# A change to a kernel

A Trainium2 kernel in raw Bass. Each change is traced through the code before it is run; then its result is given, and at the end why.

## The inputs

From the reference program:

~~~python
D_MODEL = 1024
BATCH = 1
SEQ = 512
DEPTH = 2
HEAD_DIM = 64
ATTN_W = D_MODEL // 2
N_Q_HEADS = ATTN_W // HEAD_DIM
N_KV_HEADS = N_Q_HEADS // 4
GQA_GROUP = N_Q_HEADS // N_KV_HEADS
KV_W = N_KV_HEADS * HEAD_DIM
CONV_W = D_MODEL // 4
CONV_HEADS = CONV_W // HEAD_DIM
CONV_K = 3
FFT_W = D_MODEL // 4
FFT_GROUP_DIM = 64
FFT_GROUPS = FFT_W // FFT_GROUP_DIM
MIX_W = ATTN_W + CONV_W + FFT_W
IN_SIZES = (ATTN_W, KV_W, KV_W, ATTN_W, CONV_W, CONV_W, CONV_W, CONV_W, FFT_W, FFT_W)
IN_W = sum(IN_SIZES)
GRID_W = 64
ROPE_THETA = 10000.0
ROPE_HALF = HEAD_DIM // 2
Q_BLOCK = 128
RMS_EPS = 1e-6
LN_EPS = 1e-5
DEEPNORM_ALPHA = (2 * DEPTH) ** 0.25
DEEPNORM_BETA = (8 * DEPTH) ** -0.25
ADA_SCALE = 0.1
N_EVEN = (DEPTH + 1) // 2
N_ODD = DEPTH // 2
D_FF = 2816
FFN_RES = 0.5
NORM_EPS = 1e-6
CHUNK = 64
CONV_W_2 = 4
GLA_HEADS = 4
GLA_DK = 64
GLA_DV = 128
GLA_LORA = 16
GLA_GATE_NORM = 16.0
GLA_QK = GLA_HEADS * GLA_DK
GLA_V = GLA_HEADS * GLA_DV
GDN_HEADS = 4
GDN_DK = 128
def setup_inputs(seed=0):
    out = dict(first_inputs(seed))
    for name, value in second_inputs(seed + 1).items():
        if name != "x":
            out[name + "_2"] = value
    return out
def setup_inputs(seed=0):
    import zlib
    import numpy as np
    out = dict(_drawn_inputs(seed))
    spreads = {}
    factors = {'b_ada': 4.133,
     'q_gain': 8.0,
     'k_gain': 8.0,
     'rwkv_a0_2': 3.509,
     'rwkv_k_k_2': 12.143,
     'rwkv_ln_w_2': 2.96,
     'rwkv_ln_b_2': 6.693,
     'lru_ba_2': 64.0,
     'lru_bx_2': 45.066,
     'lru_conv_b_2': 3.206}
    for name, (base, spread) in spreads.items():
        noise = np.random.default_rng([zlib.crc32(name.encode()), seed]).standard_normal(out[name].shape)
        drawn = base * np.exp(spread * noise) if base else spread * noise
        out[name] = __import__('jax').numpy.asarray(drawn.astype(out[name].dtype))
    for name, factor in factors.items():
        out[name] = (out[name] * factor).astype(out[name].dtype)
    return out
~~~

## The kernel

This version passes the check below. Parts that the changes do not touch are left out, as marked.

~~~python
from contextlib import ExitStack
import numpy as np
import concourse.bass as bass
from concourse import mybir
F32 = mybir.dt.float32
F32R = mybir.dt.float32r
ALU = mybir.AluOpType
ACT = mybir.ActivationFunctionType
AX_X = mybir.AxisListType.X
P = 128
D = 1024
T = 512
KT = D // P
TT = T // P
DEPTH = 2
ALPHA = (2 * DEPTH) ** 0.25
CH = 64
NCH = T // CH
D_FF = 2816
FT = D_FF // P
HALVES = (12, 10)
SLOTS = 4
SPLIT = 4
RING_BANKS = 6
LEAD = 3
UNIT = KT * P
LEVELS = 6
DECAY = float(np.exp(-0.5))
GA0, GC0, GF0, K0, Q0, V0, FU0, N_FIRST = 0, 4, 6, 8, 9, 13, 20, 22
CU, CC, CB = (14, 17), (15, 18), (16, 19)
# ... lines 31 to 37 stand in the diff
             *range(DRAW, DRAW + 4), *range(DZ, DZ + 4), *range(GG, GG + 4)]
EVEN_CONV = {**{U_DK + h: (4 + h, DK + h) for h in range(4)}, **{U_DQ + h: (h, DQ + h) for h in range(4)},
             **{U_DV + h: (8 + h, DV + h) for h in range(4)}}
U_SOLVE, U_STATE = 22, 25
GLR_ROW, DA_ROW, DB_ROW = 0, 32, 64
LX0, R0, RK0, RV0, WA0, GL0, N_ODD = 0, 0, 4, 8, 12, 13, 22
U_WA, U_K, U_V, U_GL, U_R, U_LY = 4, 5, 9, 13, 14, 18
SHIFTED = {U_WA: WA0, U_GL: GL0, **{U_K + j: RK0 + j for j in range(4)}, **{U_R + j: R0 + j for j in range(4)},
           **{U_V + j: RV0 + j for j in range(4)}}
STREAM = []
for _l in range(DEPTH):
    STREAM += [(f"first{_l}", N_FIRST, "k"), (f"firstout{_l}", KT, "k")]
for _i in range(DEPTH):
    for _j in range(2):
        for _q, _half in enumerate(HALVES):
            STREAM += [(f"ffn{_i}{_j}{_q}", 2 * _half, "k"), (f"down{_i}{_j}{_q}", 2 * KT, f"d{_q}")]
        if _j == 0:
            STREAM += [(f"mix{_i}", (N_EVEN, N_ODD)[_i % 2], "k"), (f"mixout{_i}", KT, "k")]
UNIT0, _n = {}, 0
for _name, _count, _kind in STREAM:
    UNIT0[_name] = _n
    _n += _count
N_UNITS = _n
IN_ARRAY, _m = {}, {"k": 0, "d0": 0, "d1": 0}
WIDTH = {"k": UNIT, "d0": HALVES[0] // 2 * P, "d1": HALVES[1] // 2 * P}
UNIT_WIDTH = []
for _name, _count, _kind in STREAM:
    IN_ARRAY[_name] = _m[_kind]
    _m[_kind] += _count
    UNIT_WIDTH += [WIDTH[_kind]] * _count
VECS = [("c", 8), ("bada", 48), ("qg", 2), ("kg", 2), ("cw", 12), ("lng", 16), ("lnb", 16),
        ("nw", 96), ("lorab", 2), ("glan", 1), ("gdnconv", 48), ("alog", 4), ("dtb", 4), ("gdnn", 1),
        ("mu", 14), ("w0", 4), ("a0", 4), ("kk", 4), ("ka", 4), ("rk", 4), ("lnw", 4), ("lnbb", 4),
        ("lconv", 16), ("lconvb", 4), ("lba", 4), ("lbx", 4), ("lam", 4),
        ("eps6", 1), ("eps5", 1), ("epsg", 1), ("one", 1)]
VCOL, _n = {}, 0
for _name, _count in VECS:
# ... lines 75 to 91 left out
def step_counter(name, sem, known, seen):
    count = [0]
    def signal(step=None):
# ... lines 95 to 98 left out
        return sem, 1
    def so_far():
        return sem, count[0]
    def done(*step):
        return sem, known.get((name, step if len(step) > 1 else step[0]), 1)
    return signal, so_far, done
def write_program(nc, known, x_in, w_k, w_d0, w_d1, w_shift, w_ada, c_in, vec_in, cst_in, small_in, dft_in, out):
    with ExitStack() as ctx:
        def sb(name, shape, dt=F32):
            return ctx.enter_context(nc.sbuf_tensor(name, shape, dt))
        def sem(name):
            return ctx.enter_context(nc.semaphore(name))
        X = sb("residual", [P, KT, T])
        with nc.sbuf_tensor("work", [P, 48, T], F32) as BIG:
            pass
        HID = sb("hidden", [P, 24, T], F32R)
        sb("outputs", [P, 8, T])
        H = sb("normed", [P, 2 * KT, T], F32R)
        RING = sb("ring", [P, SLOTS, UNIT])
        WH = sb("weights_high", [P, SPLIT, UNIT], F32R)
        WL = sb("weights_low", [P, SPLIT, UNIT], F32R)
        CST = sb("constants", [P, NC])
        VEC = sb("vectors", [P, NV])
        SMALL = sb("small_weights", [P, NS])
        GATE = sb("silu_gate", [P, 4, T])
        RSTD = sb("rstd", [P, 2, T])
        MOD = sb("modulation", [P, 2, 24])
        SHIFT = sb("bias_offset", [P, 2 + KT])
        STAT = sb("softmax_stats", [P, 4, 32])
        LRUV = sb("lru_vectors", [P, 16])
        STATE = sb("state", [P, 4 * P])
        NORM = sb("norm_columns", [P, 12])
        PS = [ctx.enter_context(nc.psum_tensor(f"bank{i}", [P, T], F32)) for i in range(8)]
        w_loaded = [sem(f"w_loaded{i}") for i in range(SLOTS)]
        unit_high = sem("unit_high")
        unit_split = sem("unit_split")
        unit_used = sem("unit_used")
        vectors_in = sem("vectors_in")
        start_in = sem("start_in")
        x_loaded = [sem(f"x_loaded{i}") for i in range(4)]
        shift_in = [sem(f"shift_in{i}") for i in range(4)]
        c_copies_in = sem("c_copies_in")
        c_again_in = sem("c_again_in")
        scale_in = [sem(f"scale_in{u}") for u in range(KT)]
        ada_in = [sem(f"ada_in{i}") for i in range(4)]
        tile_copied = sem("tile_copied")
        consts_in = sem("consts_in")
        dft_in_s = sem("dft_in")
        out_stored = sem("out_stored")
        seen = {}
        pe_signal, pe_so_far, pe_done = step_counter("pe", sem("pe_steps"), known, seen)
        act_signal, act_so_far, act_done = step_counter("act", sem("act_steps"), known, seen)
        dve_signal, dve_so_far, dve_done = step_counter("dve", sem("dve_steps"), known, seen)
        def v(name, j=0):
            return VEC[:, VCOL[name] + j:VCOL[name] + j + 1]
        def cst(name, a=0, b=None):
            c, n = CCOL[name]
            return CST[:, c + a:c + (n if b is None else b)]
        def tile(i):
            return BIG[:, i, :]
        def by_tt(ap):
            return ap.rearrange("p (t c) -> p t c", t=TT)
        def by_chunk(ap):
            return ap.rearrange("p (n c) -> p n c", c=CH)
        def mask4(name):
            return cst(name).unsqueeze(1).broadcast_to([P, TT, P])
        def mask_chunks(name):
            return cst(name + "c").unsqueeze(1).broadcast_to([P, 4, CH])
        def compact(norm):
            return norm[0] in ("post", "pln") or norm == ("ln", 1) or norm[0] == "pre" and norm[1].startswith("mix")
        def col(tt, w=P):
            return slice(tt * w, tt * w + w)
        def loaded(u):
            return w_loaded[u % SLOTS], 16 * (u // SLOTS + 1)
        COUNT = {name: count for name, count, _ in STREAM}
        COPIED, n_copied = {}, 0
        for name, count, _ in STREAM:
            if name.startswith(("first", "mix")):
                COPIED[name] = n_copied
                n_copied += count
        def dense_bank(name, j):
            if name.startswith("firstout"):
                return PS[(1, 2, 3, 4, 5, 0)[j % 6]]
            if name == "mixout1":
                return PS[1 + j % 6]
            if name.startswith("first"):
                return PS[2 + j % 4] if j < FILLING else PS[6 + j % 2]
            if name == "mix1":
                return PS[j if j < RING_BANKS else (j - RING_BANKS) % 4]
            if name == "mixout0":
                return PS[(2, 0, 1, 5, 3, 4, 6, 2)[j]]
            if name == "mix0":
                return PS[j if j < RING_BANKS else (j - RING_BANKS) % 3]
            return PS[(COPIED[name] + j) % RING_BANKS]
        def raw(j):
            return (cst("cos"), cst("sin"))[j % 2]
        def cumulated(j):
            return (tile(12), tile(23), tile(22), cst("sel"))[j]
        def gelu_input(i):
            return (raw(U_LY), raw(U_LY + 1), cst("sel"), tile(12))[i]
        def gelu_square(i):
            return (STATE[:], tile(23))[i % 2]
        def lru_square(j):
            return (tile(26), tile(27), tile(13), STATE[:])[j]
        def probs(p, s):
            return GATE[:, s, :] if p % 2 else tile(22 + s)
        FFN_GROUPS = []
        for q, half in enumerate(HALVES):
            FFN_GROUPS += [("pair", q, p, w) for p in range(half) for w in range(2)]
            FFN_GROUPS += [("down", q, t, 0) for t in range(KT)]
        def ffn_group(kind, q, n, w=0):
            return FFN_GROUPS.index((kind, q, n, w))
        def ffn_bank(*group):
            return PS[ffn_group(*group) % RING_BANKS]
# ... lines 213 to 219 stand in the diff
            return VEC[:, VCOL[name]:VCOL[name] + 4]
        Y_FIRST = [Q0, Q0 + 1, Q0 + 2, Q0 + 3, CU[0], CU[1], FU0, FU0 + 1]
        OUT_ORDER = [4, 5, 0, 1, 2, 6, 7, 3]
        TURNED_BY_FT = [CC[0], CB[0]]
        Y_MIX = [[GV, GV + 1, GV + 2, GV + 3, DQ, DQ + 1, DQ + 2, DQ + 3], [44, 45, 46, 47, 0, 1, 2, 3]]
        GSQ = [tile(25), tile(26), tile(27), cst("sel")]
        def gla_state(j, c):
            return tile(28 + 2 * j + (c - 1) // 4)[:, col((c - 1) % 4)]
        GC_ROWS, FADE = [cst("cos"), cst("sin")], [cst("sel"), STATE[:]]
        LOWER, SCORE, STATE_KEPT = [tile(28), tile(29)], [tile(30), tile(31)], tile(27)
        DXS, DXT = [tile(25), tile(26)], [cst("cos"), cst("sin")]
        DNT, DNXS = [tile(9), tile(10)], [cst("sel"), STATE[:]]
        def small(i, n=16):
            return RSTD[:, 0, 32 + 16 * i:32 + 16 * i + n]
        C_A, C_E, C_BETA, C_G, C_GC, C_TOLAST, C_EGC, C_KDEC, C_KLEN, C_D, C_QLEN, C_LAST, C_GSD, C_GRSTD, C_RATE, C_FADE = (
            0, 1, 2, 3, 4, 5, 6, 7, 8, 9, 10, 11, 13, 14, 15, 16)
        C_KSQ, C_MS, C_SD, C_RSTD = 17, 18, 19, 20
        ROW_BANK = [PS[7], PS[5], PS[7], PS[4]]
        def by_tt_head(ap):
            return ap.rearrange("p (t h) -> p t h", t=TT)
        def two_tts(g, ap):
            return ap[:, 8 * g:8 * g + 8].unsqueeze(2).broadcast_to([P, 8, CH])
        def dhead(tt, h):
            return col(4 * (tt % 2) + h, CH)
        LORA_BANKS = ((4, 5), (4, 5), (6, 7), (4, 5))
        KEYED = [tile(i) for i in (32, 33, 34, 35)]
        Z = [tile(40), tile(41), cst("sin"), cst("sel")]
        XS, XT = [tile(12), tile(22)], [tile(23), cst("cos")]
        NT, NXS = [GATE[:, 0, :], GATE[:, 1, :]], [GATE[:, 2, :], GATE[:, 3, :]]
        TOKENS = ((8, 8), (28, 36), (4, 18), (24, 24))
        TOKEN_ORDER = (range(4), (1, 2, 3, 0))
        KEPT, ONE_LESS_KA = MOD[:, 0, :], MOD[:, 1, :]
        def by_head(ap):
            return ap.rearrange("p (h c) -> p h c", c=CH)
        def mask_heads(name):
            return cst(name + "c").unsqueeze(1).broadcast_to([P, 8, CH])
# ... lines 256 to 261 left out
        def _(sp):
# ... lines 263 to 270 left out
                if u >= SLOTS:
                    sp.wait_ge(unit_split, u - SLOTS + 1)
                sp.dma_start(RING[:, u % SLOTS:u % SLOTS + 1, 0:WIDTH[kind]],
                             views[kind][:, at:at + 1, :]).then_inc(w_loaded[u % SLOTS], 16)
            def shift_load(i):
                sp.dma_start(BIG[:, 32 + 4 * i:36 + 4 * i, :], w_shift[:, 4 * i:4 * i + 4, :]).then_inc(shift_in[i], 16)
            def scale_loads(a, b):
                for u in range(a, b):
                    sp.dma_start(scale_chunk(u), w_ada[0][:, 2 * u:2 * u + 2, :]).then_inc(scale_in[u], 16)
            sp.wait_ge(x_loaded[1], 16)
            shift_load(0)
            load(0, "k", 0)
            shift_load(1)
            load(1, "k", 1)
            sp.dma_start(BIG[:, 22:24, :], c_in).then_inc(c_copies_in, 16)
            load(2, "k", 2)
            scale_loads(0, 1)
            shift_load(2)
            scale_loads(1, 3)
            shift_load(3)
            scale_loads(3, KT)
            load(LEAD, "k", LEAD)
            sp.dma_start(CST[:, early:NC], cst_in[:, early:NC]).then_inc(consts_in, 16)
            sp.dma_start(SMALL[:], small_in).then_inc(consts_in, 16)
            for name, count, kind in STREAM:
                for j in range(count):
                    if UNIT0[name] + j >= SLOTS:
                        load(UNIT0[name] + j, kind, IN_ARRAY[name] + j)
            for k in range(KT):
                sp.wait_ge(*dve_done("x", "11", k))
                sp.dma_start(out[:, k, :], X[:, k, :]).then_inc(out_stored, 16)
            sp.wait_ge(out_stored, 16 * KT)
        @block.gpsimd
        def _(pool):
            pool.wait_ge(w_loaded[SLOTS - 1], 16)
            def modulation_loads(a, b):
# ... lines 307 to 324 stand in the diff
            def mm(o, lhsT, rhs, start=True, stop=True):
                return pe.matmul(o, lhsT, rhs, start=start, stop=stop, skip_group_check=True)
            def step(ins, *name):
                ins.then_inc(*pe_signal(name if len(name) > 1 else name[0]))
            def drain(ins):
                ins.then_inc(*pe_signal())
                pe.wait_ge(*pe_so_far())
            def shift_rows(side):
                for k in range(KT):
                    if k % 4 == 0:
                        pe.wait_ge(shift_in[2 * side + k // 4], 16)
                    ins = mm(PS[side][0:1, :], v("c", k), tile(32 + KT * side + k), start=(k == 0), stop=(k == KT - 1))
                step(ins, "modrow", side)
            def shift_columns(side):
                pe.wait_ge(*act_done("modrow", side))
                for u in range(4):
                    ins = mm(PS[7][:, 4 * side + u:4 * side + u + 1], GATE[0:1, 2 + side, col(u)], v("one")[0:1])
                step(ins, "mod", side)
            def product(o, wh, wl, h, low, start, stop):
                mm(o, wh, h, start=start, stop=False)
                mm(o, wh, low, start=False, stop=False)
                return mm(o, wl, h, start=False, stop=stop)
            def unit_product(u, o, hs, ls, at, n, count, midway=None):
                wh, wl = WH[:, u % SPLIT, :], WL[:, u % SPLIT, :]
                for k in range(n):
                    x = at + k
                    if midway and k == 4:
                        midway()
                    ins = product(o, wh[:, col(k)], wl[:, col(k)], hs(x), ls(x), x == 0, x == count - 1)
                ins.then_inc(unit_used, 1)
            def leading_units(u0, banks, name):
                for j in range(LEAD):
                    pe.wait_ge(unit_split, u0 + j + 1)
                for k in range(KT):
                    pe.wait_ge(*act_done("t", name, k))
                    for j in range(LEAD):
# ... lines 361 to 455 left out
            def first_block(l):
                name = f"first{l}"
# ... lines 458 to 496 left out
                def scores(p):
# ... lines 498 to 503 left out
                    if p >= 6 and p % 4 == 2:
                        pe.wait_ge(*dve_done("yattn", l, t - 1))
# ... lines 506 to 518 left out
                def values(t):
# ... lines 520 to 526 left out
                    step(ins, "attn", l, t)
# ... lines 528 to 608 left out
            def ffn(f):
# ... lines 610 to 619 left out
                for q, half in enumerate(HALVES):
                    u0 = UNIT0[f"ffn{f}{q}"]
                    first = 0
                    if q == 0:
                        leading_units(u0, [ffn_bank("pair", 0, j // 2, j % 2)[:] for j in range(LEAD)], f)
                        first = LEAD
                    for j in range(first, 2 * half):
# ... lines 627 to 648 left out
            def even_mixer():
# ... lines 650 to 780 left out
                def key_products():
                    for h in range(4):
                        pe.wait_ge(*act_done("dsilu", h))
                    for tt in range(TT):
# ... lines 785 to 790 left out
                        for c in (2 * tt, 2 * tt + 1):
                            r = CH * (c % 2)
                            for h in range(4):
                                ins = mm(PS[3 + tt][r:r + CH, col(h)].rearrange("p (x c) -> p x c", x=2),
                                         tile(DK + h)[:, col(c, CH)], BIG[:, DK + h:DK + h + 5:4, col(c, CH)])
# ... lines 796 to 1059 left out
            def rwkv():
                def matrices(tt):
                    if tt:
                        pe.wait_ge(*dve_done("rmasked", tt - 1))
                    for bank, left in ((0, 28), (2, 4)):
                        for j in range(4):
                            for c in (2 * tt, 2 * tt + 1):
                                r = CH * (c % 2)
                                for s in range(2):
                                    f = slice(CH * s, CH * s + CH)
                                    ins = mm(PS[bank + s][r:r + CH, col(j)].rearrange("p (x c) -> p x c", x=2),
                                             tile(left + j)[f, col(c, CH)], BIG[f, j:j + 25:24, col(c, CH)])
# ... lines 1072 to 1178 left out
                def group_norm(tt, stage):
                    if stage == 0:
# ... lines 1181 to 1183 left out
                        step(mm(PS[0].rearrange("p (j c) -> p j c", j=4), cst("blk64"), BIG[:, 0:4, col(tt)]), "gmean", tt)
# ... lines 1185 to 1292 left out
        def _(act):
# ... lines 1294 to 1317 left out
                a(tile(k), tile(8 + k), ACT.Square, "sq", ("pln", l), k, chain=False)
            def residual_norm(l):
                norm = ("pln", l)
                shifted_squares(KT - 1, l)
                act.wait_ge(*pe_done("offset", norm))
                a(NORM[:, 0:4], PS[5][:, 0:T:P], ACT.Square, "off", norm, chain=False)
                variance_root(norm)
            def biased(l, k):
                act.wait_ge(*dve_done("xc2", ("ln", l + 1), k))
                a(X[:, k, :], X[:, k, :], ACT.Identity, "x", l, k, bias=v("lnb", 8 * l + k), chain=False)
            def following_norm(l):
                norm = ("ln", l)
                act.wait_ge(*dve_done("lnb"))
                for k in range(KT):
                    act.wait_ge(*dve_done("xn", ("pln", l - 1), k))
                    a(tile(k), X[:, k, :], ACT.Square, "sq", norm, k, bias=SHIFT[:, 2 + k:3 + k], chain=False)
                act.wait_ge(*pe_done("mean", norm))
                a(NORM[:, 8:12], PS[0][:, 0:T:P], ACT.Copy, "mean", norm, chain=False)
                a(NORM[:, 0:4], PS[0][:, 0:T:P], ACT.Square, "off", norm, chain=False)
                variance_root(norm)
            def high(u):
                if u >= N_UNITS:
                    return
                act.wait_ge(*loaded(u))
                if u >= SPLIT:
                    act.wait_ge(unit_used, u - SPLIT + 1)
                w = UNIT_WIDTH[u]
                nc.scalar.activation(WH[:, u % SPLIT, 0:w], RING[:, u % SLOTS, 0:w], ACT.Copy).then_inc(unit_high, 1)
            def split_tiles(name, source, after=None):
                for k in range(KT):
                    act.wait_ge(*(after or dve_done("t", name, k)))
                    a(H[:, k, :], source(k), ACT.Copy, "t", name, k, chain=False)
            def project(name, dest=None, scale=None):
                u0, c0 = UNIT0[name], COPIED[name]
                for j in range(COUNT[name]):
                    if dest is not None:
# ... lines 1354 to 1359 stand in the diff
                    if name.startswith("firstout"):
                        l = int(name[8])
                        if j == 4:
                            act.wait_ge(*pe_done("mean4", ("pln", l)))
                            a(tile(18), PS[6][:], ACT.Copy, "mean4", ("pln", l), scale=2.0, chain=False)
                            shifted_squares(0, l)
                            shifted_squares(1, l)
                        elif j == 5:
                            for k in (2, 3, 4):
                                shifted_squares(k, l)
                        elif j == 6:
                            shifted_squares(5, l)
                            shifted_squares(6, l)
                        elif j == 7:
                            root_table()
            def square_of_output(norm, k, source):
                if k == 0:
                    a(GATE[:, 2, :], source, ACT.Square, "osq", norm, 0, chain=False)
                else:
                    if k >= 3:
                        act.wait_ge(*dve_done("total", norm, k - 2))
                    a(GATE[:, k % 2, :], source, ACT.Square, "osq", norm, k, chain=False)
            def pre_norm(name, w, after):
                for k in range(KT):
                    act.wait_ge(*after(k))
                    a(H[:, k, :], X[:, k, :], ACT.Copy, "t", name, k, scale=v("nw", w * 8 + k), chain=False)
                    a(tile(k), X[:, k, :], ACT.Square, "sq", name, k, chain=False)
            def turned(name, t0, n, bank):
                for t in range(n):
                    act.wait_ge(*pe_done("turn", name, t))
                    a(tile(t0 + t), PS[bank + t][:], ACT.Copy, "turn", name, t, chain=False)
            def first_block(l):
                name = f"first{l}"
                u0, c0 = UNIT0[name], COPIED[name]
                def evict(j, func):
                    act.wait_ge(unit_used, u0 + j + 1)
# ... lines 1396 to 1409 left out
                def turned_probs(p, s):
                    act.wait_ge(*pe_done("turned", l, p, s))
                    if p % 4 == 0 and p:
                        act.wait_ge(*pe_done("attn", l, p // 4 - 1))
                    a(BIG[:, 24 + 4 * s:28 + 4 * s, col(p % 4)], by_tt(PS[4 + s][:]), ACT.Copy, "pT", l, p, s, chain=False)
# ... lines 1415 to 1417 left out
                def high_of_output(k):
                    act.wait_ge(*(dve_done("yattn", l, k) if k < 4 else dve_done("conv", l, k - 4) if k < 6 else
# ... lines 1420 to 1481 left out
            def even_mixer():
# ... lines 1483 to 1552 left out
                def solved(c):
                    tt, r = c // 2, slice(CH * (c % 2), CH * (c % 2) + CH)
                    act.wait_ge(*pe_done("dx", c))
                    a(BIG[r, DV:DV + 4, col(tt)], by_tt(PS[4][r, :]), ACT.Copy, "dv", c, chain=False)
                def output(tt):
# ... lines 1558 to 1561 left out
                    a(BIG[:, DQ:DQ + 4, col(tt)], by_tt(PS[6][:]), ACT.Copy, "dsq", tt, chain=False)
# ... lines 1563 to 1744 left out
            def rwkv():
                for tt in range(TT):
# ... lines 1747 to 1753 left out
                    for q in TOKEN_ORDER[tt > 0]:
                        base = TOKENS[q][1]
                        act.wait_ge(*pe_done("rtok", tt, q))
                        a(BIG[:, base:base + 4, col(tt)], by_tt(PS[4 + q][:]), ACT.Copy, "rtok", tt, q, chain=False)
                act.wait_ge(*pe_done("rz", 3))
                a(Z[3], PS[4][:], ACT.Copy, "rz", 3, chain=False)
                def output(tt):
                    act.wait_ge(*pe_done("ryc", 2 * tt + 1))
                    a(BIG[:, 0:4, col(tt)], by_tt(PS[7][:]), ACT.Copy, "ry", tt, chain=False)
                for half in range(2):
# ... lines 1764 to 1769 left out
                    for tt in (2 * half, 2 * half + 1):
                        act.wait_ge(*pe_done("rw", tt))
                        for odd in range(2):
                            a(BIG[:, 24:28, tt * P + CH * odd:tt * P + CH * odd + CH],
# ... lines 1774 to 1779 left out
                def square(tt):
                    act.wait_ge(*dve_done("gcentred", tt))
                    a(by_tt(tile(22)), BIG[:, 0:4, col(tt)], ACT.Square, "gsq", tt, chain=False)
# ... lines 1783 to 1785 left out
                def high_of_output(tt):
                    act.wait_ge(*dve_done("rfinal", tt))
                    if tt < 3:
                        a(H[:, 4:8, col(tt)], BIG[:, 0:4, col(tt)], ACT.Copy, "ty", tt, chain=False)
# ... lines 1790 to 1813 left out
            for l in range(DEPTH):
# ... lines 1815 to 1827 left out
                for k in range(KT):
                    act.wait_ge(*dve_done("t", f"first{l}", k))
                    a(H[:, k, :], tile(8 + k), ACT.Identity, "t", f"first{l}", k, bias=MOD[:, l, k:k + 1], chain=False)
# ... lines 1831 to 1835 left out
            for i in range(DEPTH):
                pre_norm(f"{i}0", 6 * i, lambda k: dve_done("x", "01", k) if i else dve_done("x", "first", 1, k))
# ... lines 1838 to 1854 left out
        def _(dve):
# ... lines 1856 to 1890 left out
            def normed_input(l, after):
                for k in range(KT + 1):
                    if k < KT:
                        d(stt(tile(8 + k), tile(8 + k), MOD[:, l, 8 + k:9 + k], PS[7][:] if l else RSTD[:, 1, :], ALU.mult, ALU.mult),
                          "t", f"first{l}", k, chain=False)
                    if k:
                        dve.wait_ge(*act_done("t", f"first{l}", k - 1))
                        d(stt(H[:, KT + k - 1, :], tile(7 + k), MOD[:, l, k - 1:k], H[:, k - 1, :].bitcast(F32),
                              ALU.add, ALU.subtract), "h", f"first{l}", k - 1, chain=False)
                    if k < KT - 1:
                        after(k + 1)
            def first_norm():
# ... lines 1903 to 1914 left out
                for u in range(KT):
                    ada(1, u)
# ... lines 1917 to 1966 left out
            def last_norm(l):
                for k in range(KT + 2):
# ... lines 1969 to 1972 left out
                    if 0 < k <= KT:
                        dve.wait_ge(*dve_done("xn", ("pln", l), k - 1))
                        d(ve.tensor_scalar(X[:, k - 1, :], X[:, k - 1, :], v("lnb", 8 * l + k - 1), None, ALU.add),
                          "x", "first", l, k - 1, chain=False)
# ... lines 1977 to 1979 left out
            def low_of_normed(name, w, k):
                dve.wait_ge(*act_done("t", name, k))
                d(stt(H[:, KT + k, :], X[:, k, :], v("nw", w * 8 + k), H[:, k, :].bitcast(F32), ALU.mult, ALU.subtract),
                  "h", name, k, chain=False)
            def sum_of_squares(name):
                for n in (4, 2, 1):
                    for k in range(n):
                        dve.wait_ge(*act_done("sq", name, k + n))
                        if n < 4:
                            dve.wait_ge(*dve_done("sums", name, 2 * n + k + n))
                        d(ve.tensor_tensor(tile(k), tile(k), tile(k + n), ALU.add),
                          *(("sum", name) if n == 1 else ("sums", name, n + k)), chain=False)
            def pre_norm(name, w, lows_first):
                sum_of_squares(name)
                for j in range(LEAD):
                    low(lows_first + j + SPLIT)
                reciprocal_std(("pre", name))
                low(lows_first + LEAD + SPLIT)
                if compact(("pre", name)):
                    dve.wait_ge(*act_done("rstd", ("pre", name)))
            def total_of_output(norm, k):
                if 0 < k < KT - 1:
                    dve.wait_ge(*act_done("osq", norm, k))
                    if k > 1:
                        dve.wait_ge(*dve_done("total", norm, k - 1))
                    d(ve.tensor_tensor(GATE[:, 2, :], GATE[:, 2, :], GATE[:, k % 2, :], ALU.add), "total", norm, k,
                      chain=False)
            def post_norm(name, w, factor, last_low, following=None, w2=None):
                reciprocal_std(("post", name))
                low(last_low)
                dve.wait_ge(*pe_done("spread", ("post", name)))
                for k in range(KT + 1):
                    if k < KT:
                        d(stt(tile(24 + k), tile(24 + k), v("nw", w * 8 + k), PS[7][:], ALU.mult, ALU.mult))
                        d(stt(X[:, k, :], tile(24 + k), factor, X[:, k, :], ALU.mult, ALU.add), "x", name, k, chain=False)
                    if k and following:
                        low_of_normed(following, w2, k - 1)
            def ada(q, u):
                l, part = divmod(q, 3)
                dve.wait_ge(*((ada_in[((q - 2) * KT + u) % 4], 16 * (((q - 2) * KT + u) // 4 + 1)) if q > 1 else (scale_in[u], 16)))
                w = scale_chunk(u) if q == 1 else ada_chunk((q - 2) * KT + u)
                d(ve.scalar_tensor_tensor(out=w, in0=w, scalar=v("one"), in1=BIG[:, 22:24, :], op0=ALU.mult, op1=ALU.mult,
                                          accum_out=MOD[:, l, 8 * part + u:8 * part + u + 1]), "ada", q - 1, u,
                  chain=(u == KT - 1))
                if u == KT - 1:
                    m = MOD[:, l, 8 * part:8 * part + 8]
                    d(stt(m, m, 1.0 if part else 0.0, VEC[:, VCOL["bada"] + 8 * q:VCOL["bada"] + 8 * q + 8], ALU.add, ALU.add),
                      chain=(q == 1))
            def shift():
                dve.wait_ge(*pe_done("mod", 1))
                d(ve.tensor_tensor(MOD[:, 0, 0:8], PS[7][:, 0:8], VEC[:, VCOL["bada"]:VCOL["bada"] + 8], ALU.add), "shift0",
                  chain=False)
            def first_block(l):
                name = f"first{l}"
                u0, c0 = UNIT0[name], COPIED[name]
                def normed(i):
                    dve.wait_ge(*act_done("rsd", l, i))
                    r, x = tile(17 + i), tile(ROPED[i])
                    d(ve.reciprocal(r, r))
                    d(stt(x, x, v("qg" if i else "kg", l), r, ALU.mult, ALU.mult), "rn", l, i)
                def roped(i):
                    dve.wait_ge(*pe_done("rot", l, i))
                    r, x = tile(17 + i), tile(ROPED[i])
                    d(ve.tensor_tensor(r, PS[7][:], cst("sin"), ALU.mult), "rotated", l, i, chain=False)
                    d(ve.tensor_tensor(x, x, cst("cos"), ALU.mult))
                    d(ve.tensor_tensor(x, x, r, ALU.add), "rope", l, i)
                for j in range(FILLING):
                    low(u0 + j + SPLIT)
# ... lines 2048 to 2058 stand in the diff
                        normed(j - K0)
                    if 2 <= j - K0 < 7:
                        roped(j - K0 - 2)
                def largest(p, s):
                    w = 2 * p + s
                    d(ve.reduce_max(STAT[:, 0, w:w + 1], PS[2 * (p % 2) + s][:], AX_X))
                    d(ve.tensor_scalar(STAT[:, 1, w:w + 1], STAT[:, 0, w:w + 1], -0.125, None, ALU.mult),
                      "negmax", l, p, s, chain=False)
                def scaled_probs(p, s):
                    w = 2 * p + s
                    dve.wait_ge(*act_done("exp", l, p, s))
                    d(ve.reciprocal(STAT[:, 3, w:w + 1], STAT[:, 2, w:w + 1]))
                    d(ve.tensor_scalar(probs(p, s), probs(p, s), STAT[:, 3, w:w + 1], None, ALU.mult), "probs", l, p, s)
                def gated(t):
                    dve.wait_ge(*pe_done("attn", l, t))
                    d(ve.tensor_tensor(tile(Q0 + t), PS[0][:], tile(GA0 + t), ALU.mult), "yattn", l, t, chain=False)
                def conv(j, part):
                    u, y, w = GATE[:, 3, :], tile(CU[j]), 6 * l + j
                    if part == 0:
                        dve.wait_ge(tile_copied, c0 + CB[j] + 1)
                        d(ve.tensor_tensor(u, tile(CC[j]), tile(CU[j]), ALU.mult))
                        d(ve.tensor_scalar(y, u, v("cw", w + 2), None, ALU.mult))
                    elif part == 1:
                        d(stt(y[:, 1:T], u[:, 0:T - 1], v("cw", w), y[:, 1:T], ALU.mult, ALU.add))
                        d(stt(y[:, 0:T - 1], u[:, 1:T], v("cw", w + 4), y[:, 0:T - 1], ALU.mult, ALU.add))
                    else:
                        d(ve.tensor_tensor(y, y, tile(CB[j]), ALU.mult))
                        d(ve.tensor_tensor(y, y, tile(GC0 + j), ALU.mult), "conv", l, j)
                def folded(j):
                    x, back = tile(FU0 + j)[:, 1:T // 2], tile(FU0 + j)[:, T - 1:T // 2:-1]
                    dve.wait_ge(tile_copied, c0 + FU0 + j + 1)
                    if j == 0:
                        d(ve.memset(GATE[:, 3, 0:T:T // 2], 0.0), chain=False)
                    d(ve.tensor_tensor(difference(j, 1), x, back, ALU.subtract))
                    d(ve.tensor_tensor(x, x, back, ALU.add), "folded", l, j, chain=False)
                for p in range(PAIRS + 1):
                    for s in range(2):
                        if p:
                            scaled_probs(p - 1, s)
                    if p < PAIRS:
                        dve.wait_ge(*pe_done("score", l, p))
                        largest(p, 0)
                        largest(p, 1)
                    if p % 4 == 1 and p > 1:
                        gated(p // 4 - 1)
                    if p == 12:
                        folded(1)
                    if p % 2 == 0 and 2 <= p <= 12:
                        low(u0 + FILLING + p // 2 - 1 + SPLIT)
                    if 3 <= p <= 5:
                        conv(0, p - 3)
                    if 9 <= p <= 11:
                        conv(1, p - 9)
                    if p == 11:
                        folded(0)
                name = f"firstout{l}"
                def low_of_output(k):
                    dve.wait_ge(*act_done("t", name, k))
                    d(ve.tensor_tensor(H[:, KT + k, :], tile(Y_FIRST[k]), H[:, k, :].bitcast(F32), ALU.subtract),
                      "h", name, k, chain=False)
                for k in OUT_ORDER[:2]:
                    low_of_output(k)
                for j in range(2):
                    dve.wait_ge(*pe_done("four", l, j))
                    d(ve.tensor_tensor(tile(Y_FIRST[6 + j]), PS[6 + j][:], tile(GF0 + j), ALU.mult), "four", l, j,
                      chain=False)
# ... lines 2125 to 2130 stand in the diff
                    d(ve.tensor_tensor(tile(8 + k), X[:, k, :], tile(18), ALU.subtract), "xs", norm, k, chain=False)
                def square_sum(k):
                    dve.wait_ge(*act_done("sq", norm, k))
                    d(ve.tensor_tensor(tile(0), tile(0), tile(k), ALU.add), *(("qsum", norm) if k == 5 else ()))
                for k in range(KT):
                    dve.wait_ge(tile_copied, COPIED[f"firstout{l}"] + k + 1)
                    if l and k == 0:
                        dve.wait_ge(*act_done("x", l - 1, KT - 1))
                    d(stt(X[:, k, :], X[:, k, :], ALPHA, tile(24 + k), ALU.mult, ALU.add), "res", l, k)
                    if k == 1:
                        d(ve.tensor_tensor(tile(16), X[:, 0, :], X[:, 1, :], ALU.add))
                    elif 2 <= k <= 3:
                        d(ve.tensor_tensor(tile(16), tile(16), X[:, k, :], ALU.add), *(("rsum4", norm) if k == 3 else ()))
                    elif k == 4:
                        d(ve.tensor_tensor(tile(17), tile(16), X[:, k, :], ALU.add))
                    elif k > 4:
                        d(ve.tensor_tensor(tile(17), tile(17), X[:, k, :], ALU.add), *(("rsum", norm) if k == 7 else ()))
                    if k == 5:
                        d(stt(tile(17), tile(18), -8.0, tile(17), ALU.mult, ALU.add))
                        for i in (2, 3, 4):
                            shifted(i)
                        square_sum(1)
                        square_sum(2)
                    elif k == 6:
                        shifted(5)
                        shifted(6)
                        for i in (3, 4, 5):
                            square_sum(i)
                    if k < 6:
                        low(UNIT0[f"firstout{l}"] + k + SPLIT)
                    if k == 4:
                        dve.wait_ge(*act_done("mean4", norm))
                        shifted(0)
                        shifted(1)
                residual_norm(l)
            def project_scaled(name):
# ... lines 2167 to 2207 left out
            def even_mixer():
# ... lines 2209 to 2325 left out
                def from_values(c):
                    tt, r = c // 2, slice(CH * (c % 2), CH * (c % 2) + CH)
                    dve.wait_ge(*pe_done("dks", c))
                    x = BIG[r, DV:DV + 4, col(tt)]
# ... lines 2330 to 2344 left out
                def delta_gated(tt):
                    dve.wait_ge(*act_done("dsq", tt))
                    dve.wait_ge(*act_done("silu", U_DZ + 3))
                    o = BIG[:, DQ:DQ + 4, col(tt)]
                    d(stt(o, o, v("gdnn"), BIG[:, DZ:DZ + 4, col(tt)], ALU.mult, ALU.mult), "dgated", tt, chain=False)
# ... lines 2350 to 2358 left out
                def delta_scaled(tt):
                    dve.wait_ge(*pe_done("drows", tt))
                    dve.wait_ge(*dve_done("dgated", tt))
                    o = BIG[:, DQ:DQ + 4, col(tt)]
# ... lines 2363 to 2598 left out
            def rwkv():
                dve.wait_ge(unit_used, UNIT0["mix1"] + N_ODD)
                for tt in range(TT):
# ... lines 2602 to 2617 left out
                    for s in range(2):
                        at = slice(tt * P + CH * s, tt * P + CH * s + CH)
                        masked(BIG[:, 28:32, at], s, 0, "incl")
                        masked(BIG[:, 4:8, at], 2 + s, 0, "incl", *(("rmasked", tt) if s else ()))
# ... lines 2622 to 2700 left out
                def group_norm(tt, stage):
                    y = BIG[:, 0:4, col(tt)]
# ... lines 2703 to 2870 left out
def _constants():
# ... lines 2872 to 2885 left out
    first = p % 32 < 16
    perm[p[first] + 16, p[first]] = -1.0
    perm[p[~first] - 16, p[~first]] = 1.0
# ... lines 2889 to 2928 left out
def kernel(**inputs):
# ... lines 2930 to 2935 left out
    w_shift = a["w_ada"][0, :, 0:D].reshape(KT, P, 2, T).transpose(1, 2, 0, 3).reshape(P, 16, T)
    w_ada = np.stack([a["w_ada"][l, :, q * D:q * D + D].T.reshape(KT, P, 2, T).transpose(1, 0, 2, 3).reshape(P, 16, T)
                      for l in range(DEPTH) for q in range(3) if l or q])
    c_in = np.broadcast_to(a["c"].reshape(1, 2, T), (P, 2, T))
    constants, dft = _constants()
    x = a["x"][0].T.reshape(KT, P, T).transpose(1, 0, 2)
    arrays = {"x_in": x, "w_k": w_k, "w_d0": w_d0, "w_d1": w_d1, "w_shift": w_shift, "w_ada": w_ada, "c_in": c_in, "vec_in": _vectors(a), "cst_in": constants,
# ... lines 2943 to 2956 left out
~~~

## The check

Each version is built for the chip and then run in the instruction-level simulator with its race detector on. The run must end, and the outputs must be finite and agree with the reference within bounds. A version can fail by a data race, a semaphore race, a deadlock, NaN or inf, wrong values, a read of memory that it has not written, or a refusal by the build. The simulator fills memory that was never written with NaN and refuses most reads of bytes that still belong to an earlier tile.

## Change 1, to the kernel above

~~~diff
--- before.py
+++ after.py
@@ -31,7 +31,7 @@
 ROPED = (K0, Q0, Q0 + 1, Q0 + 2, Q0 + 3)
 FILLING = 16
 PAIRS = 16
-GATE1 = 3 * KT
+SCALE1, GATE1 = 2 * KT, 3 * KT
 U_SM, U_GK, U_GQ, U_GV, U_DK, U_DQ, U_DV, U_DZ, U_GG, N_EVEN = 0, 1, 3, 5, 9, 13, 17, 21, 25, 29
 SM, GK, GQ, GV, DRAW, DK, DQ, DV, DZ, GG = 0, 1, 3, 5, 9, 13, 17, 1, 21, 9
 EVEN_TILE = [SM, GK, GK + 1, GQ, GQ + 1, *range(GV, GV + 4), *range(DRAW, DRAW + 4), *range(DZ, DZ + 4),
@@ -213,7 +213,8 @@
         def scale_chunk(u):
             return GATE[:, 0:2, :] if u == 7 else BIG[:, (24, 26, 28, 30, 16, 18, 20)[u]:(26, 28, 30, 32, 18, 20, 22)[u], :]
         def ada_chunk(m):
-            return BIG[:, 24 + 2 * (m % 4):26 + 2 * (m % 4), :]
+            first = 0 if SCALE1 + 4 <= m < GATE1 else 24
+            return BIG[:, first + 2 * (m % 4):first + 2 + 2 * (m % 4), :]
         def difference(j, a=0, b=2 * P):
             return GATE[:, 3, 2 * P * j + a:2 * P * j + b]
         def v4(name):
@@ -307,18 +308,22 @@
                 for m in range(a, b):
                     if m < 4:
                         pool.wait_ge(*dve_done("ada", 0, m))
+                    elif m == SCALE1:
+                        pool.wait_ge(*pe_done("attn", 0, 3))
+                        pool.dma_start(BIG[:, 22:24, :], c_in).then_inc(c_again_in, 16)
+                    elif m == SCALE1 + 4:
+                        pool.wait_ge(*dve_done("yattn", 0, 3))
                     elif m == GATE1:
                         pool.wait_ge(*dve_done("res", 0, KT - 1))
-                        pool.dma_start(BIG[:, 22:24, :], c_in).then_inc(c_again_in, 16)
                     elif m < GATE1 or m >= GATE1 + 4:
                         pool.wait_ge(*dve_done("ada", 1 + (m - 4) // KT, (m - 4) % KT))
                     pool.dma_start(ada_chunk(m), w_ada[1 + m // KT][:, 2 * (m % KT):2 * (m % KT) + 2, :]).then_inc(ada_in[m % 4], 16)
             def dft_load(l):
                 pool.wait_ge(tile_copied, COPIED[f"first{l}"] + N_FIRST)
                 pool.dma_start(BIG[:, 32:36, :], dft_in).then_inc(dft_in_s, 16)
-            modulation_loads(0, GATE1)
+            modulation_loads(0, SCALE1)
             dft_load(0)
-            modulation_loads(GATE1, 4 * KT)
+            modulation_loads(SCALE1, 4 * KT)
             dft_load(1)
         @block.tensor
         def _(pe):
@@ -1354,6 +1359,8 @@
                         act.wait_ge(unit_used, u0 + j + 1)
                         if name.startswith("mixout"):
                             square_of_output("mix" + name[6], j, dense_bank(name, j)[:])
+                        elif name == "firstout0":
+                            act.wait_ge(*dve_done("ada", 3, KT - 1 if j == 4 else j // 2))
                         nc.scalar.activation(tile(dest + j), dense_bank(name, j)[:], ACT.Copy,
                                              scale=1.0 if scale is None else scale(j)).then_inc(tile_copied, 1)
                     high(u0 + j + SPLIT)
@@ -2048,11 +2055,9 @@
                     if l == 0:
                         if j == K0 + 1:
                             dve.wait_ge(consts_in, 32)
-                        for m in range(3 * j, 3 * j + 3) if j < KT else ():
+                        for m in range(2 * j, 2 * j + 2) if j < KT else ():
                             ada(2 + m // KT, m % KT)
                     elif j < KT:
-                        if j == 0:
-                            dve.wait_ge(c_again_in, 16)
                         ada(2 + GATE1 // KT, j)
                     if K0 <= j < V0:
                         dve.wait_ge(tile_copied, c0 + j + 1)
@@ -2125,6 +2130,10 @@
                 gated(3)
                 for k in OUT_ORDER[2:]:
                     low_of_output(k)
+                if l == 0:
+                    dve.wait_ge(c_again_in, 16)
+                    for u in range(KT):
+                        ada(4, u)
             def residual(l):
                 norm = ("pln", l)
                 def shifted(k):
~~~

### Trace

1. The diff in order.
   - Constant `SCALE1 = 16` is added beside `GATE1 = 24`.
   - `ada_chunk(m)` puts m=20..23 in BIG tiles 0..7. Other chunks stay in tiles 24..31.
   - Pool loads: m=16 gets a wait on `attn 0 3` plus the reload of `c_in` into tiles 22:24 (`c_again_in`). m=20 gets a wait on `yattn 0 3`. m=24 loses the reload. `dft_load(0)` now comes after m=15.
   - ACT, `firstout0`: a new wait on `("ada", 3, ...)` before each eviction.
   - DVE, first block: two chunks per j instead of three for l=0, and the `c_again_in` wait leaves l=1.
   - DVE, end of first block 0: waits `c_again_in`, then runs `ada(4, u)` for u=0..7.

2. Chunk numbering. `ada(q,u)` uses m = (q-2)*8+u and signals `"ada", q-1, u`. The j loop for l=0 takes m=0,1 at j=0, m=6,7 at j=3 and m=14,15 at j=7, so q=2 and q=3 are complete. The eight `ada(4,u)` are m=16..23, and l=1 takes m=24..31. Every chunk is consumed once and in order, so the numbering holds.

3. Tiles 24..31 at m=16. Does the load overwrite transposed probabilities? `turned_probs` writes `BIG[:, 24 + 4 * s:28 + 4 * s, col(p % 4)]`, and `values(3)` ends with `step(ins, "attn", l, t)`. The load waits for that step. Chunk m=12, also in tiles 24:26, was consumed by DVE at j=6. DVE then made the probabilities that feed attn 3, so dropping the wait on `ada 2 4` costs nothing. m=17..19 wait on `ada 2 5..7`, done at j=6 and 7. Any use of tiles 24..31 by the Fourier part is in lines left out.

4. Tiles 22:24. The probabilities of even p sit there, the last being p=14. PE transposes them before attn 3, so the `c_in` reload comes after the last reader. Does anything printed overwrite c before l=1 uses it at j<8? The residual writes tiles 0..18 and 24..31, and the Fourier outputs are tiles 20 and 21. No printed write touches 22 or 23. The removed l=1 wait is covered by the earlier wait of the same DVE queue.

5. Tiles 0..7 at m=20. The readers are `tile(GA0 + t)` in `gated`, `tile(GC0 + j)` in `conv` and `tile(GF0 + j)` in `four`. All are on DVE and all are issued no later than `gated(3)`, which signals `yattn 0 3`. The Trainium skill calls VectorE's queue strict FIFO, so the signal covers them. The next writer is ACT's `shifted_squares(0, l)` after j=4, and ACT has waited for `ada 3 7` by then. Closed for bytes.

6. ACT evictions to `tile(dest + j)`, with dest 24 as read by the residual. j=0,1 wait `ada 3 0` (tiles 24:26); j=2,3 wait u=1 (26:28); j=4 waits u=7; j=5 waits u=2 (28:30); j=6,7 wait u=3 (30:32). Each covers its chunk.

7. Can these waits close a cycle? ACT at j=0 needs DVE `ada(4,0)`. DVE needs `c_again_in` and m=16, and those need attn 3. The lows before it need ACT's `t` steps, which the printed text places in `first_block` ahead of the projection. m=21..23 wait `ada 3 1..3`, produced from m=17..19. DVE reaches u=4 after u=3. No cycle appears in the printed lines.

8. MOD for layer 1. `ada(4,7)` chains, and the bias addition to MOD[:,1,8:16] follows unchained. Its reader `normed_input(1)` comes after chained `res` operations of the residual on the same engine. Closed.

9. The semaphore counts. The load increments `ada_in[m % 4]` by 16. DVE waits `16 * (m // 4 + 1)` on it:
   - m=0: `ada_in[0]` >= 16
   - m=12: `ada_in[0]` >= 64
   - m=16: `ada_in[0]` >= 80
   - m=20: `ada_in[0]` >= 96
   
   What keeps m+4 from being in flight with m? For ordinary m it is `pool.wait_ge(*dve_done("ada", 1 + (m - 4) // KT, (m - 4) % KT))`: chunk m-4 has been consumed, so its 16 increments have arrived.

10. The same question for each new branch.
   - m=16: m=12 was waited for by DVE long before attn 3. Fine.
   - m=20: the `elif m == SCALE1 + 4` branch replaces the wait on `("ada", 3, 0)`. Only `yattn 0 3` remains.
   - m=21..23: these take the general branch with `ada 3 1`, `3 2`, `3 3`. Fine.
   - m=24: `res 0 7` follows `ada(4,4)` in DVE order, so m=20 has landed.

11. Does `yattn 0 3` imply that m=16 has landed? On Pool, m=16 is issued after attn 3, then m=17..19 with waits already met, then m=20 after `yattn 0 3`. On DVE, `gated(3)` waits attn 3 and performs one multiplication. It comes before `low_of_output` for the remaining outputs, before the `c_again_in` wait and before `ada(4,0)`. The DVE wait `ada_in[0] >= 80` is therefore later than `yattn 0 3`, and nothing upstream of `yattn 0 3` looks at chunk 16.

12. Can the overlap be real? Each chunk is 128 * 2 * 512 * 4 = 524,288 bytes, and the equal-sized `c_in` copy is queued ahead of m=16. One 512-column multiplication is much shorter than these transfers. m=16 and m=20 can both be outstanding on `ada_in[0]`, which stands at 64. The next 16 increments, taking it to 80, may be a mixture of both DMAs.

13. Does the common Pool queue order them? The Trainium skill's DMA page says two DMAs through the same engine and queue are not ordered, and that two DMAs in flight on one semaphore let an earlier threshold be passed by the later DMA's increments. `c_again_in` is a separate semaphore of a separate DMA and gives nothing about m=16. The suspicion stands: the wait for 80 can be met by different increments, and `ada(4,0)` may then read tiles 24:26 while they are still landing.

14. Ranking. Tiles, numbering and dependencies close on the printed lines. The fault met first is the ambiguous wait on `ada_in[0]` at 80, since m=20 can be issued before m=16 is known complete. The unordered read of tiles 24:26 is its consequence. The forecast is a semaphore race. The remaining doubt is whether the detector treats DMAs of one queue as completing in order.

Verdict before the run: it fails with a semaphore race (chance of passing: 17 in 100).

### Result

The version failed with a semaphore race.

~~~text
SemaphoreRace: DVE (I-19381) waits for semaphore $127 ada_in0 >= 80, which can be met by Pool (I-988) (incremented it to 80) and also by Pool (I-996) (incremented it to 96): on hardware the wait may pass after either.
~~~

## Trying a fix

Step 10 of the trace, with step 11, found this fault: I-19381 is `ada(4,0)` waiting for 80, I-988 the load m=16 and I-996 m=20, whose own total is 96. Pool must know that m=16 landed before issuing m=20; waiting there keeps the `yattn 0 3` gate.

~~~diff
--- before.py
+++ after.py
@@ -314,4 +314,5 @@
                     elif m == SCALE1 + 4:
                         pool.wait_ge(*dve_done("yattn", 0, 3))
+                        pool.wait_ge(ada_in[0], 16 * (SCALE1 // 4 + 1))
                     elif m == GATE1:
                         pool.wait_ge(*dve_done("res", 0, KT - 1))
~~~

Loads m=0, 4, 8, 12 and 16 bring `ada_in[0]` to 80, so m=20 is now issued only after the increments that DVE counts. The Pool wait needs only an already issued load, so it adds no cycle. m=21 to 23 already wait for `ada 3 1` to `ada 3 3`. The remaining risk is a byte race in left-out lines, such as Fourier use of tiles 22 to 31, or a count hidden by the first message. Chance of passing: 83 in 100.

The patched version passed the check.

The pass confirms that `ada_in[0]` at 80 now has one meaning, and the feared byte race or count fault did not show; the patched version was not run on a chip. The patch cures the fault. It gives up the overlap of m=20 with m=16, because Pool holds m=20 until chunk 16 has landed. Separate semaphores for m=20 to 23 would be another place to mend.

## Why change 1 failed

A threshold identifies a DMA only when no later DMA on the same semaphore can be in flight before the threshold is reached. The rule comes from the message and from the Trainium skill's DMA page: completions of two DMAs sharing a semaphore can mix, and stale reads were observed on trn2. Before the change, the general wait on `("ada", 3, 0)` protected m=20. A chip could read tiles 24:26 too early in the failing version and get a wrong modulation (not run).

The trace in hindsight. The forecast was right. Step 10 found the dropped wait, step 11 decided the case by the order of the DVE signals, and step 13 supplied the rule. The result settles the doubt in step 14 for this wait: the detector does not take the increments of these two Pool DMAs on `ada_in[0]` as arriving in order. Steps 3 and 7 left part of their closure to lines not printed, and step 8 relied on the unprinted helper `d`. The pass of the patched version agrees with them in the simulator.

To carry over. When a special branch replaces the wait on a buffer's previous consumer because the new load goes to other memory, check whether that wait also kept two DMAs from being in flight on one completion semaphore.
